# A change to a kernel

A Trainium2 kernel in Tile. Each change is traced through the code before it is run; then its result is given, and at the end why.

## The inputs

From the reference program:

~~~python
D_MODEL = 1024
BATCH = 1
SEQ = 1024
DEPTH = 1
PLE_DIM = 256
GRID_W = 64
H_DIFF = 4
DH_DIFF = 64
DV_DIFF = 2 * DH_DIFF
H_NA = 8
DH_NA = 64
WIN_R = 8
WIN_C = 16
N_BUCKETS = 32
MAX_DIST = 128
Q_BLOCK = 128
W_A = H_DIFF * DV_DIFF
W_B = H_NA * DH_NA
D_MIX = W_A + W_B
SPLITS = (
    2 * H_DIFF * DH_DIFF,
    2 * H_DIFF * DH_DIFF,
    W_A,
    W_A,
    W_B,
    W_B,
    W_B,
    W_B,
)
D_IN = sum(SPLITS)
EPS = 1e-6
NEG = -1e30
kernel_name = "hybrid_diffattn_natten_encoder_layer"
_first_inputs = setup_inputs
_narrow_inputs = setup_inputs
~~~

The reference program's inputs, by name, type and shape:

~~~text
x: float32 [1, 1024, 1024]
p: float32 [1, 1, 1024, 256]
norm_g: float32 [1, 1024]
w_in: float32 [1, 1024, 4096]
w_out: float32 [1, 1024, 1024]
q_norm_a: float32 [1, 64]
k_norm_a: float32 [1, 64]
lam_q1: float32 [1, 64]
lam_k1: float32 [1, 64]
lam_q2: float32 [1, 64]
lam_k2: float32 [1, 64]
subln_g: float32 [1, 128]
t5_bias: float32 [32, 4]
q_norm_b: float32 [1, 64]
k_norm_b: float32 [1, 64]
na_rpb: float32 [1, 8, 15, 31]
w_ple_gate: float32 [1, 1024, 1024]
w_ple_proj: float32 [1, 256, 1024]
~~~

## The kernel

This version passes the check below. Parts that the changes do not touch are left out, as marked.

~~~python
from contextlib import ExitStack
import concourse.bass as bass
import concourse.tile as tile
from concourse import mybir
from concourse._compat import with_exitstack
F32 = mybir.dt.float32
F32R = mybir.dt.float32r
I32 = mybir.dt.int32
AF = mybir.ActivationFunctionType
OP = mybir.AluOpType
DRAM = bass.MemoryType.DRAM
PSUM = bass.MemoryType.PSUM
P = 128
D = 1024
S = 1024
D_IN = 4096
# ... lines 17 to 22 stand in the diff
OSC = 2.0 ** -40
FMAX_SC = 2.0 ** 48 * (1.0 - 2.0 ** -24)
def ap_of(t, off, dims):
    return bass.AP(tensor=t.tensor, offset=t.offset + off, ap=[list(d) for d in dims])
# ... lines 27 to 33 stand in the diff
    psp = ctx.enter_context(tc.tile_pool(name="psp", bufs=1, space=PSUM))
    dr = ctx.enter_context(tc.tile_pool(name="dr", bufs=1, space=DRAM))
    ctx.enter_context(tc.manual_schedule())
    cnt = [0]
    def nm(s):
        cnt[0] += 1
        return f"{s}_{cnt[0]}"
    def T8(shape, dt=F32, n="t8"):
        return sb.tile(shape, dt, name=nm(n), tag="b8", bufs=16)
    def T4(shape, dt=F32, n="t4"):
        return sb.tile(shape, dt, name=nm(n), tag="b4", bufs=8)
# ... lines 45 to 55 stand in the diff
        n = nm(n)
        return sb.tile(shape, dt, name=n, tag=n, bufs=1)
    def PS(shape, n="ps"):
        return psp.tile(shape, F32, name=nm(n), tag="ps", bufs=4)
    def PS2(shape, n="ps2"):
        return psp.tile(shape, F32, name=nm(n), tag="ps2", bufs=2)
    def DT(shape, dt=F32, n="d"):
        n = nm(n)
        return dr.tile(shape, dt, name=n, tag=n, bufs=1)
    def raw(a):
        return a.bitcast(F32) if a.dtype == F32R else a
    def ld(o, i):
        return nc.sync.dma_start(raw(o), raw(i))
    def st(o, i):
        return nc.sync.dma_start(raw(o), raw(i))
    def stp(o, i):
        return nc.gpsimd.dma_start(raw(o), raw(i))
    cast = nc.gpsimd.dma_start
    mm = nc.tensor.matmul
# ... lines 75 to 99 stand in the diff
    G.iota(jp, pattern=[[1, P]], base=0, channel_multiplier=-1)
    idn = CT([P, P], n="idn")
    V.tensor_scalar(idn, jp, 0.0, None, op0=OP.is_equal)
    nhalf = CT([P, 16], n="nhalf")
# ... lines 104 to 126 stand in the diff
        cs = slice(c * 512, c * 512 + 512)
        for k in range(2):
            act(wph[:, k, cs], wpr[:, k, cs], AF.Copy)
            (G if c else V).tensor_tensor(wpl[:, k, cs], wpr[:, k, cs], wph.bitcast(F32)[:, k, cs], op=OP.subtract)
    def warm(n):
        ps = PS([P, P], "warm")
        for i in range(n):
            mm(ps, idn, idn, start=True, stop=True)
    ppd = [DT([P, D], n="ppd") for _ in range(8)]
    phl = {}
    po = {}
    pst = []
# ... lines 139 to 145 stand in the diff
        V.tensor_tensor(l, tp, h.bitcast(F32), op=OP.subtract)
        phl[t] = (h, l)
# ... lines 148 to 154 stand in the diff
            ps = PS([P, 512], "pps")
            for i, (a, w) in enumerate(((h, wph), (l, wph), (h, wpl))):
                for k in range(2):
                    mm(ps, a[:, k], w[:, k, cs], start=(i + k == 0), stop=(i + k == 3))
            if c == 0:
                act(o[:, cs], ps, AF.Copy, scale=0.5)
            else:
                V.tensor_scalar(o[:, cs], ps, 0.5, None, op0=OP.mult)
        if c1 == 2:
            pst.append(lambda: st(ppd[t], o))
# ... lines 165 to 175 stand in the diff
        ss = TS([P, 1], n="xss")
        hat = TA([P, D], n="xhat")
        act(hat, xt, AF.Square, accum_out=ss)
        ms = TS([P, 1], n="xms")
# ... lines 180 to 239 stand in the diff
        sh, sl = qst[0]
        for u in us:
            tp = PS([P, 4, P], "qtp")
            for g in range(4):
                nc.tensor.transpose(tp[:, g], qn[:, u, g * P:(g + 1) * P], idn)
            if n == "qb":
                i0 = lambda r: tp.rearrange("p g (r j c) -> p g r j c", r=2, j=4)[:, :, r]
                sel_ = lambda s, r: s.rearrange("p g (j r c) -> p g j r c", j=4, r=4)[:, :, :, 2 * u + r]
                for r in range(2):
                    act(sel_(sh, r), i0(r), AF.Copy)
                for r in range(2):
                    V.tensor_tensor(sel_(sl, r), i0(r), sel_(sh.bitcast(F32), r), op=OP.subtract)
            else:
                cs = slice(u * P, u * P + P)
                if n[0] == "k":
                    sc = gk[:, 0:1] if n == "ka" else gk[:, 1:2]
                    act(sh[:, :, cs], tp, AF.Copy, scale=sc)
                    V.scalar_tensor_tensor(sl[:, :, cs], tp, sc, sh.bitcast(F32)[:, :, cs],
                                           op0=OP.mult, op1=OP.subtract)
                else:
                    act(sh[:, :, cs], tp, AF.Copy)
                    low = lambda cs=cs, tp=tp: V.tensor_tensor(sl[:, :, cs], tp, sh.bitcast(F32)[:, :, cs],
                                                               op=OP.subtract)
                    if len(us) == 1:
                        zl.append(low)
                    else:
                        low()
        if us[-1] == 1:
            pst.append(lambda: qk_store(n, t0, sh, sl))
    qst = {}
    def qk_store(n, t0, sh, sl):
        for s, d in zip((sh, sl), qkd[n]):
            if n == "qb":
                q4, r0 = t0 // 4, 4 * ((t0 // 2) % 2)
                for g in range(4):
                    st(ap_of(d, g * P * S + q4 * 512 + r0 * 16, [[S, P], [128, 4], [1, 64]]),
# ... lines 276 to 336 stand in the diff
        pr = T15([P, 2, 64], n="lpr")
        V.tensor_tensor(pr, lv[:, 0:4:2], lv[:, 1:4:2], op=OP.mult)
        dt_ = TS([P, 2], n="ldot")
        V.tensor_reduce(dt_, pr, op=OP.add, axis=mybir.AxisListType.X)
        V.tensor_scalar(dt_, dt_, 88.0, None, op0=OP.min)
        ex = TS([P, 2], n="lex")
        act(ex, dt_, AF.Exp)
        lm = TS([P, 1], n="lam")
        V.tensor_tensor(lm, ex[:, 0:1], ex[:, 1:2], op=OP.subtract)
        V.tensor_scalar(lm, lm, LAM_INIT, -1.0, op0=OP.add, op1=OP.mult)
        V.tensor_scalar(nlam, lm, 1e25, -1e25, op0=OP.min, op1=OP.max)
        bt = [T4([4, D], n="bt") for _ in range(2)]
        ps = PS([P, 512], "t5ps")
        mm(ps[:, 0:256], t5t, selt, start=True, stop=True)
        act(bt[0][:, 896:1024], ps[0:4, 0:128], AF.Copy)
        act(bt[1][:, 0:128], ps[0:4, 128:256], AF.Copy)
        V.tensor_copy(bt[0][:, 0:896], ps[0:4, 0:1].to_broadcast([4, 896]))
        V.tensor_copy(bt[1][:, 128:1024], ps[0:4, 255:256].to_broadcast([4, 896]))
        for g in range(2):
            st(btd[:, g * D:(g + 1) * D], bt[g])
    zraw = {}
    zw = {}
    def z_load(col):
        r = T4([P, 8, P], n="zraw")
        ld(r, w_in[:, col:col + P].rearrange("(k q) d -> q k d", q=P))
        zraw[col] = r
    def z_split(col, k0=0, k1=8):
        r = zraw[col]
# ... lines 365 to 376 stand in the diff
    def z_low():
        while zl:
            zl.pop(0)()
    def z_fin():
        while zp:
            zp.pop(0)()
    def z_mm(col, us):
        z_low()
        w = zw[col]
        for hf in range(2):
            a, b = hf * 512, hf * 512 + 512
            ps = PS([P, 512], "zps")
            for kc in range(8):
                mm(ps, w[:, 0, kc], xh(kc, a, b), start=(kc == 0), stop=False)
                mm(ps, w[:, 0, kc], xl(kc, a, b), start=False, stop=False)
                mm(ps, w[:, 1, kc], xh(kc, a, b), start=False, stop=(kc == 7))
                if kc < 7:
                    yield 3
            th = T2([P, 512], n="zth")
            act(th, ps, AF.Tanh, scale=0.5)
            def fin(th=th, ps=ps, hf=hf):
                V.scalar_tensor_tensor(th, th, 1.0, ps, op0=OP.add, op1=OP.mult)
                us[hf] = th
                if col < COL["qb"]:
                    st(uad[(col - COL["za"]) // P][:, hf * 512:hf * 512 + 512], th)
            zp.append(fin)
# ... lines 403 to 405 left out
    kb = {}
    qb = {}
    Rt = {}
    Vw = {}
    def load_k(pr):
        k1 = T8([P, 2, S], F32R, n="K1")
        h, l = qkd["kb"]
        for (dst, s) in ((k1[0:64], h), (k1[64:128], l), (K2[pr % 2][0:64], h)):
            ld(dst, s[pr].rearrange("(h d) s -> d h s", h=2))
        kb[pr] = k1
    def load_q(pr, R):
        q1 = T4([P, 2, 512], F32R, n="Q1")
        h, l = qkd["qb"]
        for (dst, s) in ((q1[0:64], h), (q1[64:128], h), (Q2[R][0:64], l)):
            ld(dst, s[pr, :, R * 512:(R + 1) * 512].rearrange("(h d) s -> d h s", h=2))
        qb[pr, R] = q1
    def load_r(pr):
        r = []
        for h in range(2):
            t = TA([P, 752], n="R")
            ld(t, ap_of(rpbp, (2 * pr + h) * 23 * 48 + 1, [[48, 8], [1, 16], [1, 752]]))
            r.append(t)
        Rt[pr] = r
    def load_v(pr, R, j):
        w = WID[j]
        v = T15([P, 3, P], n="Vw")
        for m in range(3):
            r0 = 4 * R + 4 * m
            ld(v[0:4 * w, m], ap_of(vbd, (r0 * 64 + COL0[j]) * 512 + pr * P, [[64 * 512, 4], [512, w], [1, P]]))
        Vw[pr, R, j] = v
    na = {}
    def na_s(pr, R, j):
        w = WID[j]
        n = 12 * w
        r0 = 4 if R else 0
        pss = PS2([P, 2, 512], "nsp")
        for h in range(2):
            for i, (q, k) in enumerate(((qb[pr, R], kb[pr]), (Q2[R], K2[pr % 2]))):
                kv = k[:, h].rearrange("p (r c) -> p r c", c=64)[:, r0:r0 + 12, COL0[j]:COL0[j] + w]
                mm(pss[:, h, 0:n].rearrange("p (r c) -> p r c", c=w), q[:, h, j * P:(j + 1) * P], kv,
                   start=(i == 0), stop=(i == 1))
        na[pr, R, j] = pss
    def na_e(pr, R, j):
        w = WID[j]
        n = 12 * w
        U0 = 0 if R else 4
        V0 = 8 if j == 0 else 0
        pss = na[pr, R, j]
        s = TA([P, 2, 384], n="nas")
        z = TN([P, 2], n="naz")
        m = TN([P, 2], n="nam")
        na[pr, R, j] = (s, z)
        for h in range(2):
            V.tensor_tensor_reduce(out=s[:, h, 0:n].rearrange("p (r c) -> p r c", c=w),
                                   in0=pss[:, h, 0:n].rearrange("p (r c) -> p r c", c=w),
                                   in1=back(Rt[pr][h][:, :], (15 - U0) * 48 + 31 - V0, [[-48, 12], [-1, w]]),
                                   scale=-1.0, scalar=BIG,
                                   op0=OP.add, op1=OP.min, accum_out=m[:, h:h + 1])
            act(s[:, h, 0:n], s[:, h, 0:n], AF.Exp, bias=m[:, h:h + 1], scale=-1.0, accum_out=z[:, h:h + 1])
    def na_n(pr, R, j):
        n = 12 * WID[j]
        s, z = na[pr, R, j]
        rz = TN([P, 2], n="narz")
        V.reciprocal(rz, z)
        for h in range(2):
            V.tensor_scalar(s[:, h, 0:n], s[:, h, 0:n], rz[:, h:h + 1], None, op0=OP.mult)
    pts = {}
    def na_t(pr, R, j):
        k4 = 4 * WID[j]
        s = na.pop((pr, R, j))[0]
        tp = PS2([P, 2, 512], "ntp")
# ... lines 477 to 484 left out
    def na_pv(pr, R, j):
        k4 = 4 * WID[j]
        r = pts.pop((pr, R, j))
        v = Vw.pop((pr, R, j))
        ps = PS([P, P], "npv")
        for m in range(3):
            for h in range(2):
                mm(ps[64 * h:64 * h + 64], v[0:k4, m, 64 * h:64 * h + 64], r[0:k4, h, m],
# ... lines 493 to 495 left out
    def na_y(pr, R, j):
        ps = pvs.pop((pr, R, j))
        y = T15([P, 8, 16], n="nay")
        view = lambda a: a.rearrange("p (R r j c) -> p R r j c", R=2, r=8, j=4)[:, R, :, j]
        V.tensor_tensor(y, ps.rearrange("p (r c) -> p r c", c=16),
                        ub[pr][R].rearrange("p (r j c) -> p r j c", r=8, j=4)[:, :, j], op=OP.mult)
        if (R, j) == (0, 0):
            ybt[pr] = T8([P, 2, S], F32R, n="yb")
        t = ybt[pr]
        act(view(t[:, 0]), y, AF.Copy)
        G.tensor_tensor(view(t[:, 1]), y, view(t.bitcast(F32)[:, 0]), op=OP.subtract)
        if (R, j) == (1, 3):
            for i in range(2):
# ... lines 509 to 525 stand in the diff
        r = T4([P, D], n="wor")
        ld(r, w_out[half * 512 + kc * P:half * 512 + (kc + 1) * P, :])
        wor[half, kc] = r
    def split_wout(half, kc):
        g, k = divmod(kc, 2)
        if k == 0:
            wo[half, g] = (T8([P, 2, D], F32R, n="woh"), T8([P, 2, D], F32R, n="wol"))
        h, l = wo[half, g]
        sc = sclw[:, half:half + 1]
        r = wor.pop((half, kc))
        act(h[:, k], r, AF.Copy, scale=sc)
        zl.append(lambda: V.scalar_tensor_tensor(l[:, k], r, sc, h.bitcast(F32)[:, k], op0=OP.mult, op1=OP.subtract))
# ... lines 538 to 541 left out
    def load_kd(h):
        k = T8([P, 2, S], F32R, n="K")
        for i in range(2):
            ld(k[64 * i:64 * i + 64], qkd["ka"][i][h].rearrange("(m d) s -> d m s", m=2))
        kd[h] = k
    def load_qd(h, hf):
        r = []
        for i in range(2):
            q = T4([P, 2, 512], F32R, n="Q")
            for g in range(2):
                ld(q[64 * g:64 * g + 64], qkd["qa"][i][h, :, hf * 512:(hf + 1) * 512].rearrange("(m d) s -> d m s", m=2))
            r.append(q)
        qd[h, hf] = r
    def load_vd(h):
        r = []
        for i in range(2):
            v = T4([P, 8, P], F32R, n="V")
            ld(v, vad[i][:, h * P:(h + 1) * P].rearrange("(k q) d -> q k d", q=P))
            r.append(v)
        vd[h] = r
    def load_t(h):
        t = T8([P, 1920], n="T")
        ld(t, ap_of(btd, h * 2048, [[1, P], [1, 1920]]))
# ... lines 565 to 570 left out
    zseq = [("zb", 0), ("zb", 1), ("za", 0), ("zb", 2), ("za", 1), ("zb", 3), ("za", 2), ("za", 3)]
    def z_stream():
        for i, (n, g) in enumerate(zseq):
            col = COL[n] + g * P
            if i + 2 < len(zseq):
                z_load(COL[zseq[i + 2][0]] + zseq[i + 2][1] * P)
            u = {}
            if n == "zb":
                ub[g] = u
# ... lines 580 to 587 stand in the diff
    def fill(n):
        z_low()
        while done[0] < n:
            c = next(zs, None)
            if c is None:
                return
            done[0] += c
    units = [(pr, R, j) for pr in range(4) for R in range(2) for j in range(4)]
    def pre(i):
        if i >= len(units):
            return
        pr, R, j = units[i]
        if j == 0:
            if R == 0:
                load_q(pr, 1)
            elif pr + 1 < 4:
                load_q(pr + 1, 0)
        if (R, j) == (0, 2) and pr + 1 < 4:
            load_k(pr + 1)
        if (R, j) == (1, 2) and pr + 1 < 4:
# ... lines 608 to 679 stand in the diff
    V.memset(sclw[:, 1:2], 0.5)
    yaT = []
    xpd = [DT([P, D], n="xpd") for _ in range(8)]
    def load_yb(t):
        yt = T4([P, 2, 4, P], F32R, n="ybt")
        for i in range(2):
            ld(yt[:, i], ybd[i][:, :, t * P:(t + 1) * P].rearrange("g p s -> p g s"))
        return yt
    def load_xr(t, c):
        xt = T2([P, 512], n="xr")
        ld(xt, x[t * P:(t + 1) * P, c * 512:(c + 1) * 512])
        return xt
    def outb():
# ... lines 693 to 696 left out
        for t in range(8):
# ... lines 698 to 700 left out
            for c in range(2):
                cs = slice(c * 512, c * 512 + 512)
                xt = xn
# ... lines 704 to 706 left out
                for k in range(4):
                    wh, wl = woh[k // 2][:, k % 2, cs], wol[k // 2][:, k % 2, cs]
# ... lines 709 to 726 left out
    def d_s(i, m):
        h, qt = divmod(i, 8)
        hf, u = divmod(qt, 4)
# ... lines 730 to 734 left out
        ps = PS2([P, S], "dsp")
# ... lines 736 to 743 left out
        ps = tls[m]
# ... lines 745 to 747 left out
        V.tensor_tensor_reduce(out=s, in0=ps, in1=back(Td[h][:, :], 1919 - (896 - P * qt), [[-1, S]]), scale=-1.0,
                               scalar=BIG, op0=OP.add, op1=OP.min, accum_out=mx)
# ... lines 750 to 752 left out
        (s1, s2), z = [v[0] for v in sd[i][0]], sd[i][1]
# ... lines 754 to 759 left out
        act(s2, s2, AF.Copy, scale=c)
        G.tensor_tensor(s1, s1, s2, op=OP.add)
    aT = {}
    tps = {}
    def d_t(i, g):
# ... lines 765 to 767 left out
        s1 = sd[i][0][0][0]
# ... lines 769 to 771 left out
        tp = PS([P, 4, P], "dtp")
# ... lines 773 to 794 left out
        ps = pvst[pi][0][:, 0:256]
# ... lines 796 to 801 left out
    def d_pv2(pi):
        pb, ut = pvst[pi]
        ps = pb[:, 0:256]
        oc = T15([P, 256], n="oc")
        V.tensor_tensor(oc, ps, ut, op=OP.mult)
        sq = T15([P, 256], n="osq")
        act(sq, ps, AF.Square, scale=OSC)
        pvst[pi] = (oc, sq)
    fst = {}
    def d_ss(pi):
        oc, sq = pvst[pi]
        ps = PS([P, 512], "dss")
# ... lines 814 to 824 left out
        G.tensor_tensor(t, t, r1, op=OP.mult)
        ind = TS([P, 2], n="ind")
        G.tensor_scalar(ind, t, FMAX_SC, OSC, op0=OP.is_le, op1=OP.mult)
        G.tensor_scalar(t, t, 1.0 / P, EPS * OSC * OSC, op0=OP.mult, op1=OP.add)
        G.tensor_tensor(f, t, nhalf[:, 0:2], op=OP.pow)
        G.tensor_tensor(ind, ind, r1, op=OP.mult)
        G.tensor_tensor(f, f, ind, op=OP.mult)
# ... lines 832 to 835 left out
        ps = pb[:, 0:256].rearrange("p (a b) -> p a b", a=2)
# ... lines 837 to 839 left out
    def d_y(pi):
        h, q2 = divmod(pi, 4)
        oc, _ = pvst.pop(pi)
        ps = fst.pop(pi)[:, 0:256]
        y = T15([P, 256], n="y")
        V.tensor_tensor(y, oc, ps, op=OP.mult)
# ... lines 846 to 867 left out
    def outa(t):
        xt = TA([P, D], n="x1")
# ... lines 870 to 872 left out
        for c in range(2):
            cs = slice(c * 512, c * 512 + 512)
            ps = pss[:, cs]
            for k in range(4):
                yh, yl = yaT[k // 2]
                wh, wl = wo[0, k // 2][0][:, k % 2, cs], wo[0, k // 2][1][:, k % 2, cs]
# ... lines 879 to 881 left out
        V.tensor_tensor(xt, pss, xt, op=OP.add)
        x1[t] = xt
    def x1_trans(t):
        xt = x1[t]
        h = T4([P, 8, P], F32R, n="x1h")
        l = T4([P, 8, P], F32R, n="x1l")
        for g in range(2):
            tp = PS([P, 4, P], "x1p")
# ... lines 890 to 895 left out
    def gate(t):
        h, l = x1T.pop(t)
        xt = x1.pop(t)
        for c in range(2):
            cs = slice(c * 512, c * 512 + 512)
            pp = T2([P, 512], n="ppl")
            ld(pp, ppd[t][:, cs])
            ps = PS([P, 512], "gps")
            for k in range(8):
                wh, wl = wgh[k // 2][:, k % 2, cs], wgl[k // 2][:, k % 2, cs]
# ... lines 906 to 926 left out
    NU = len(units)
    RATE = 10.0
    for i in range(NU + 3):
        if i < NU:
            pre(i + 1)
        if 0 < i <= NU:
            na_t(*units[i - 1])
        if i == 0:
            pass
        elif i < NU:
            na_e(*units[i])
        elif i < NU + 2:
            d_e(0, i - NU)
        fill(6 + RATE * (i + 0.5))
# ... lines 941 to 952 stand in the diff
            na_n(*units[i])
        if i + 1 < NU:
            na_s(*units[i + 1])
        else:
            d_s(*divmod(i + 1 - NU, 2))
        fill(6 + RATE * (i + 1))
        if 0 < i <= NU:
            na_pv(*units[i - 1])
# ... lines 961 to 967 left out
    def filler(i, m):
        z_low()
# ... lines 970 to 1041 left out
def _consts():
# ... lines 1043 to 1047 left out
    sel = np.zeros((32, 2048), np.float32)
    for i, (a, bk) in enumerate(starts):
        e = starts[i + 1][0] if i + 1 < len(starts) else 1024
        sel[bk, a + 1023:e + 1023] = 1.0
    sel[:, :2047] = sel[:, 2046::-1].copy()
    sel = sel[:, 896:1152]
    rows, cols = np.arange(16), np.arange(64)
    rs = np.clip(rows - 4, 0, 8)
# ... lines 1056 to 1063 left out
    for r in range(16):
        for c in range(64):
            oh[rs[r], r // 8, c // 16, r % 8, c % 16] = 1.0
            oh[9 + cs[c], r // 8, c // 16, r % 8, c % 16] = 1.0
    return oh.reshape(64, 1024), pen.reshape(64, 1024), sel
def kernel(**inputs):
    import numpy as np
    import concourse.bacc as _bacc
    from concourse.bass_utils import run_bass_kernel_spmd as _run
    a = {k: np.asarray(v) for k, v in inputs.items()}
    two = lambda n: np.concatenate([a[n][0], a[n][0]])
    rpb = np.zeros((8, 23, 48), a["na_rpb"].dtype)
# ... lines 1076 to 1082 stand in the diff
        "lamv": np.stack([a["lam_q1"][0], a["lam_k1"][0], a["lam_q2"][0], a["lam_k2"][0]]),
        "t5": a["t5_bias"], "rpb": rpb[:, ::-1, ::-1], "w_gate": a["w_ple_gate"][0], "w_ple": a["w_ple_proj"][0],
        "onehot": oh, "pen": pen, "sel": sel,
    }
    r32 = ("onehot", "pen")
    nc = _bacc.Bacc("TRN2", target_bir_lowering=False, num_devices=1)
    arrays, args = {}, []
    for n, v in arr.items():
# ... lines 1091 to 1093 left out
        args.append(nc.dram_tensor(f"in_{n}_dram", v.shape, dt, kind="ExternalInput").ap())
    args.append(nc.dram_tensor("out_0_dram", (S, D), F32, kind="ExternalOutput").ap())
    with tile.TileContext(nc) as tc:
        layer_kernel(tc, *args)
    r = _run(nc, [arrays], core_ids=[0])
    return r.results[0]["out_0_dram"].reshape(1, S, D)
~~~

## The check

Each version is built for the chip and then run in the instruction-level simulator with its race detector on. The run must end, and the outputs must be finite and agree with the reference within bounds. A version can fail by a data race, a semaphore race, a deadlock, NaN or inf, wrong values, a read of memory that it has not written, or a refusal by the build. The simulator fills memory that was never written with NaN and refuses most reads of bytes that still belong to an earlier tile. Tile gives a tile its slot at its first write; tiles of one tag take their slots in the order in which the code first writes them, while other ready work may be reordered; a deadlock over slots is found when the kernel is built.

## Change 1, to the kernel above

~~~diff
--- before.py
+++ after.py
@@ -17,6 +17,7 @@
 EPS = 1e-6
 LAM_INIT = 0.8 - 0.6 * 1.0
 BIG = 3.0e38
+NB2 = 11
 COL = dict(qa=0, ka=512, va=1024, za=1536, qb=2048, kb=2560, vb=3072, zb=3584)
 COL0 = (0, 8, 24, 40)
 WID = (24, 32, 32, 24)
@@ -27,7 +28,7 @@
 def back(t, off, dims):
     return bass.AP(tensor=t.tensor, offset=t.offset + off, ap=[list(t.ap[0])] + [list(d) for d in dims])
 @with_exitstack
-def layer_kernel(ctx, tc, x, p, ngT, w_in, w_out, gains, lamv, t5p, rpbp, w_gate, w_ple,
+def layer_kernel(ctx, tc, x, p, ngr, w_in, w_out, gains, lamv, t5p, rpbp, w_gate, w_ple,
                  onehot, pen, sel, out):
     nc = tc.nc
     sb = ctx.enter_context(tc.tile_pool(name="sb", bufs=1))
@@ -45,11 +46,13 @@
     def TA(shape, dt=F32, n="ta"):
         return sb.tile(shape, dt, name=nm(n), tag="a4", bufs=6)
     def T2(shape, dt=F32, n="t2"):
-        return sb.tile(shape, dt, name=nm(n), tag="b2", bufs=6)
+        return sb.tile(shape, dt, name=nm(n), tag="b2", bufs=NB2)
     def T15(shape, dt=F32, n="t15"):
-        return sb.tile(shape, dt, name=nm(n), tag="b15", bufs=6)
+        return sb.tile(shape, dt, name=nm(n), tag="b2", bufs=NB2)
     def TS(shape, dt=F32, n="ts"):
-        return sb.tile(shape, dt, name=nm(n), tag="sm", bufs=18)
+        return sb.tile(shape, dt, name=nm(n), tag="sm", bufs=16)
+    def T16(shape, dt=F32, n="t16"):
+        return sb.tile(shape, dt, name=nm(n), tag="s16", bufs=5)
     def TN(shape, dt=F32, n="tn"):
         return sb.tile(shape, dt, name=nm(n), tag="nz", bufs=10)
     def CT(shape, dt=F32, n="c"):
@@ -75,25 +78,25 @@
     act = nc.scalar.activation
     V = nc.vector
     G = nc.gpsimd
-    pts_ = {}
-    def load_p(g):
-        pts_[g] = T4([P, 4, 256], n="p")
-        for i in range(2):
-            ld(pts_[g][:, 2 * i:2 * i + 2],
-               p[g * 512 + i * 256:g * 512 + i * 256 + 256, :].rearrange("(t q) d -> q t d", q=P))
+    pt_ = T8([P, 8, 256], n="p")
     wpr = T8([P, 2, D], n="wpr")
     wpv = w_ple.rearrange("(k q) d -> q k d", q=P)
     xts = {}
-    def load_x(t):
-        xts[t] = T4([P, D], n="x")
-        ld(xts[t], x[t * P:(t + 1) * P, :])
+    def load_p(i):
+        ld(pt_[:, 2 * i:2 * i + 2], p[i * 256:i * 256 + 256, :].rearrange("(t q) d -> q t d", q=P))
+    def load_x(i):
+        xt = T8([P, 2, D], n="x")
+        for u in range(2):
+            t = 2 * i + u
+            ld(xt[:, u], x[t * P:(t + 1) * P, :])
+            xts[t] = xt[:, u]
     load_p(0)
     for c in range(2):
         for k in range(2):
             ld(wpr[:, k, c * 512:c * 512 + 512], wpv[:, k, c * 512:c * 512 + 512])
-    ng = CT([P, 8], n="ng")
-    ld(ng, ngT)
     load_x(0)
+    ngb = T8([P, D], n="ngb")
+    ld(ngb, ap_of(ngr, 0, [[0, P], [1, D]]))
     gv = CT([P, 5], n="gv")
     ld(gv, gains)
     jp = T15([P, P], I32, "jp")
@@ -104,23 +107,110 @@
     V.memset(nhalf, -0.5)
     ones = CT([P, 1], n="ones")
     V.memset(ones, 1.0)
+    PAIRS = (("kb", "vb"), ("qb", "ka"), ("va", "qa"))
+    ORDER = (("P1", "P2", "P6", "P7", "P4", "P5", "P3"),) * 2 + (("P1", "P2", "P6", "P5", "P3", "P7", "P4"),)
+    LEFT = dict(P1="A11", P2="A12", P6="S2", P5="S1", P3="S4", P7="S3", P4="A22")
+    RIGHT = {
+        "P1": ((1, 0, 0),),
+        "P2": ((1, 1, 0),),
+        "P6": ((1, 1, 1), (-1, 0, 1), (1, 0, 0)),
+        "P5": ((1, 0, 1), (-1, 0, 0)),
+        "P3": ((1, 1, 1),),
+        "P7": ((1, 1, 1), (-1, 0, 1)),
+        "P4": ((1, 1, 0), (-1, 1, 1), (1, 0, 1), (-1, 0, 0)),
+    }
+    chunks = [(pi, pr_, k) for pi in range(3) for pr_ in ORDER[pi] for k in range(4)]
+    steps = [(pi, pr_, h) for pi in range(3) for pr_ in ORDER[pi] for h in range(2)]
     raws = {}
     wts = {}
-    def load_w(c, i):
-        r = T4([P, 2, 512], n="wraw")
-        ld(r, w_in[i * 256:(i + 1) * 256, c:c + 512].rearrange("(k q) d -> q k d", q=P))
-        raws[c, i] = r
-    def split_w(c, i):
-        r = raws.pop((c, i))
-        if i % 2 == 0:
-            wts[c, i // 2] = (T8([P, 4, 512], F32R, n="wh"), T8([P, 4, 512], F32R, n="wl"))
-        h, l = wts[c, i // 2]
-        for k in range(2):
-            kc = 2 * i + k
-            o = kc % 4
-            act(h[:, o], r[:, k], AF.Copy, scale=ng[:, kc:kc + 1])
-            V.scalar_tensor_tensor(l[:, o], r[:, k], ng[:, kc:kc + 1], h.bitcast(F32)[:, o],
-                                   op0=OP.mult, op1=OP.subtract)
+    t3 = {}
+    SHARED = (0, 1)
+    def w_load(j):
+        if j >= len(chunks):
+            return
+        pi, pr_, k = chunks[j]
+        terms = RIGHT[pr_]
+        if pi in SHARED:
+            terms = {"P7": (), "P4": ((1, 1, 0), (-1, 0, 0))}.get(pr_, terms)
+        ts = []
+        for sg, rh, ch in terms:
+            r = T2([P, 512], n="wraw")
+            c, r0 = COL[PAIRS[pi][ch]], rh * 512 + k * P
+            ld(r, w_in[r0:r0 + P, c:c + 512])
+            ts.append((sg, r))
+        raws[j] = ts
+    def w_sum(j):
+        if j >= len(chunks):
+            return
+        pi, pr_, k = chunks[j]
+        ts = raws[j]
+        if pi in SHARED and pr_ == "P7":
+            raws[j] = t3[pi, k]
+            return
+        if pi in SHARED and pr_ == "P4":
+            ts.insert(1, (-1, t3.pop((pi, k))))
+        if pi in SHARED and pr_ == "P6":
+            (_, r), (_, o), (_, q) = ts
+            G.tensor_tensor(r, r, o, op=OP.subtract)
+            t3[pi, k] = r
+            G.tensor_tensor(q, q, r, op=OP.add)
+            raws[j] = q
+            return
+        r = ts[0][1]
+        for sg, o in ts[1:]:
+            G.tensor_tensor(r, r, o, op=OP.add if sg > 0 else OP.subtract)
+        raws[j] = r
+    def w_split(j):
+        if j >= len(chunks):
+            return
+        r = raws.pop(j)
+        w = T4([P, 2, 512], F32R, n="w")
+        wts[chunks[j]] = w
+        act(w[:, 0], r, AF.Copy)
+        V.tensor_tensor(w[:, 1], r, w.bitcast(F32)[:, 0], op=OP.subtract)
+    psb = {}
+    def step_mm(i, k0, k1):
+        pi, pr_, h = steps[i]
+        new = pr_ in ("P1", "P6", ORDER[pi][3], ORDER[pi][5])
+        if new and k0 == 0:
+            psb[h] = PS2([P, 2, 512], "ips")
+        lh, ll = XA[LEFT[pr_]]
+        for k in range(k0, k1):
+            w = wts[pi, pr_, k]
+            for u in range(2):
+                a = (2 * h + u) * P
+                ps = psb[h][:, u]
+                mm(ps, lh[:, k, a:a + P], w[:, 0], start=(new and k == 0), stop=False)
+                mm(ps, lh[:, k, a:a + P], w[:, 1], start=False, stop=False)
+                mm(ps, ll[:, k, a:a + P], w[:, 0], start=False, stop=(k == 3))
+    U = {}
+    def step_evac(i):
+        pi, pr_, h = steps[i]
+        ps = psb[h]
+        hs = slice(2 * h, 2 * h + 2)
+        if pr_ == "P1":
+            if h == 0:
+                U[0] = T8([P, 4, 512], n="U2")
+            act(U[0][:, hs], ps, AF.Copy)
+            return None
+        if pr_ == "P6":
+            V.tensor_tensor(U[0][:, hs], ps, U[0][:, hs], op=OP.add)
+            return None
+        if pr_ == ORDER[pi][3]:
+            if h == 0:
+                U[1] = T8([P, 4, 512], n="U3")
+            V.tensor_tensor(U[1][:, hs], ps, U[0][:, hs], op=OP.add)
+            return None
+        c = TA([P, 2, 512], n="C")
+        if pr_ == "P2":
+            act(c, ps, AF.Copy)
+        else:
+            V.tensor_tensor(c, ps, U[pr_ == ORDER[pi][5]][:, hs], op=OP.add)
+        ch = {"P2": 0, "P4": 0}.get(pr_, 1)
+        half = 0 if pr_ in ("P2", "P3") else 1
+        if pr_ == ORDER[pi][5]:
+            ch, half = 1, 1
+        return PAIRS[pi][ch], 4 * half + 2 * h, c
     wph = T8([P, 2, D], F32R, n="wph")
     wpl = T8([P, 2, D], F32R, n="wpl")
     def split_ple(c):
@@ -139,7 +229,7 @@
     def ple_t(t):
         tp = PS([P, 2, P], "tp")
         for k in range(2):
-            nc.tensor.transpose(tp[:, k], pts_[t // 4][:, t % 4, k * P:(k + 1) * P], idn)
+            nc.tensor.transpose(tp[:, k], pt_[:, t, k * P:(k + 1) * P], idn)
         h = T15([P, 2, P], F32R, "ph")
         l = T15([P, 2, P], F32R, "pl")
         act(h, tp, AF.Copy)
@@ -148,7 +238,7 @@
     def ple_mm(t, c0=0, c1=2):
         h, l = phl[t]
         if c0 == 0:
-            po[t] = T4([P, D], n="pp")
+            po[t] = TA([P, D], n="pp")
         o = po[t]
         for c in range(c0, c1):
             cs = slice(c * 512, c * 512 + 512)
@@ -165,11 +255,17 @@
     def ple_st():
         while pst:
             pst.pop(0)()
-    xnT = [(T8([P, 2, S], F32R, n="xh"), T8([P, 2, S], F32R, n="xl")) for _ in range(4)]
+    XA = {}
+    a21d = DT([P, 2, 4, 512], F32R, n="a21")
+    def x_tiles(*names):
+        for n in names:
+            XA[n] = (T8([P, 4, 512], F32R, n="xh"), T8([P, 4, 512], F32R, n="xl"))
+    def xq(kc, hf):
+        return XA["A%d%d" % (hf + 1, kc // 4 + 1)]
     def xh(kc, a, b):
-        return xnT[kc // 2][0][:, kc % 2, a:b]
+        return xq(kc, a // 512)[0][:, kc % 4, a % 512:a % 512 + b - a]
     def xl(kc, a, b):
-        return xnT[kc // 2][1][:, kc % 2, a:b]
+        return xq(kc, a // 512)[1][:, kc % 4, a % 512:a % 512 + b - a]
     xhats = {}
     def x_norm(t):
         xt = xts.pop(t)
@@ -180,60 +276,71 @@
         V.tensor_scalar(ms, ss, 1.0 / D, EPS, op0=OP.mult, op1=OP.add)
         rs = TS([P, 1], n="xrs")
         G.tensor_tensor(rs, ms, nhalf[:, 0:1], op=OP.pow)
-        V.tensor_scalar(hat, xt, rs, None, op0=OP.mult)
+        V.scalar_tensor_tensor(hat, xt, rs, ngb, op0=OP.mult, op1=OP.mult)
         xhats[t] = hat
-    def x_trans(t, g0=0, g1=4):
-        hat = xhats[t]
-        for g in range(g0, g1):
-            tp = PS([P, 2, P], "xtp")
-            for k in range(2):
-                kc = 2 * g + k
-                nc.tensor.transpose(tp[:, k], hat[:, kc * P:(kc + 1) * P], idn)
-            h, l = xnT[g]
-            act(h[:, :, t * P:(t + 1) * P], tp, AF.Copy)
-            V.tensor_tensor(l[:, :, t * P:(t + 1) * P], tp,
-                            h.bitcast(F32)[:, :, t * P:(t + 1) * P], op=OP.subtract)
-    def x_trans_all(t):
-        hat = xhats[t]
-        ts = slice(t * P, (t + 1) * P)
-        pt = [PS([P, 4, P], "xta") for _ in range(2)]
+    def split(n, ts, src, low):
+        h, l = XA[n]
+        act(h[:, :, ts], src, AF.Copy)
+        low.tensor_tensor(l[:, :, ts], src, h.bitcast(F32)[:, :, ts], op=OP.subtract)
+    def x_trans(t):
+        hat = xhats.pop(t)
+        u = t % 4
+        ts = slice(u * P, u * P + P)
+        pt = [PS([P, 4, P], "xtp") for _ in range(2)]
         for b in range(2):
             for k in range(4):
                 kc = 4 * b + k
                 nc.tensor.transpose(pt[b][:, k], hat[:, kc * P:(kc + 1) * P], idn)
-        for b in range(2):
-            for g in range(2):
-                act(xnT[2 * b + g][0][:, :, ts], pt[b][:, 2 * g:2 * g + 2], AF.Copy)
-            for g in range(2):
-                V.tensor_tensor(xnT[2 * b + g][1][:, :, ts], pt[b][:, 2 * g:2 * g + 2],
-                                xnT[2 * b + g][0].bitcast(F32)[:, :, ts], op=OP.subtract)
-    def inproj(c, t, ps, k0=0, k1=8):
-        a, b = t * P, t * P + P
-        for kc in range(k0, k1):
-            wh, wl = wts[c, kc // 4]
-            o = kc % 4
-            mm(ps, xh(kc, a, b), wh[:, o], start=(kc == 0), stop=False)
-            mm(ps, xh(kc, a, b), wl[:, o], start=False, stop=False)
-            mm(ps, xl(kc, a, b), wh[:, o], start=False, stop=(kc == 7))
+        if t < 4:
+            split("A11", ts, pt[0], V)
+            split("A12", ts, pt[1], V)
+            return
+        a21 = T2([P, 4, P], n="a21")
+        act(a21, pt[0], AF.Copy)
+        sp = TA([P, 2, 4, P], F32R, n="a21s")
+        act(sp[:, 0], pt[0], AF.Copy)
+        s1 = T2([P, 4, P], n="s1")
+        V.tensor_tensor(s1, pt[1], a21, op=OP.add)
+        split("A22", ts, pt[1], V)
+        f = lambda n, i: XA[n][i].bitcast(F32)[:, :, ts]
+        s2 = T2([P, 4, P], n="s2")
+        G.tensor_tensor(s2, s1, f("A11", 0), op=OP.subtract)
+        G.tensor_tensor(s2, s2, f("A11", 1), op=OP.subtract)
+        split("S2", ts, s2, V)
+        split("S1", ts, s1, V)
+        s4 = T2([P, 4, P], n="s4")
+        G.tensor_tensor(s4, f("A12", 0), s2, op=OP.subtract)
+        G.tensor_tensor(s4, s4, f("A12", 1), op=OP.add)
+        split("S4", ts, s4, V)
+        V.tensor_tensor(sp[:, 1], a21, sp.bitcast(F32)[:, 0], op=OP.subtract)
+        pst.append(lambda: st(a21d[:, :, :, ts], sp))
+        s3 = T2([P, 4, P], n="s3")
+        G.tensor_tensor(s3, f("A11", 0), a21, op=OP.subtract)
+        G.tensor_tensor(s3, s3, f("A11", 1), op=OP.add)
+        split("S3", ts, s3, V)
+    def x_reload():
+        XA["A21"] = (T8([P, 4, 512], F32R, n="xh"), T8([P, 4, 512], F32R, n="xl"))
+        for i in range(2):
+            ld(XA["A21"][i], a21d[:, i])
     qkd = {n: (DT([4, P, S], F32R, n=n + "h"), DT([4, P, S], F32R, n=n + "l")) for n in ("qa", "ka", "qb", "kb")}
     vad = (DT([S, 512], F32R, n="vah"), DT([S, 512], F32R, n="val"))
     vbd = DT([S, 512], n="vb")
     gk = CT([P, 2], n="gk")
     g64 = lambda v: v.rearrange("p u (g d) -> p (u g) d", d=64)
     def qk_norm1(ps):
-        sq = TA([P, 2, 512], n="sq")
-        act(sq, ps, AF.Square)
-        ss = TS([P, 16], n="qss")
-        V.tensor_reduce(ss, g64(sq), op=OP.add, axis=mybir.AxisListType.X)
-        ms = TS([P, 16], n="qms")
+        ss = T16([P, 16], n="qss")
+        for u in range(2):
+            sq = T2([P, 512], n="sq")
+            act(sq, ps[:, u], AF.Square)
+            V.tensor_reduce(ss[:, 8 * u:8 * u + 8], sq.rearrange("p (g d) -> p g d", d=64), op=OP.add,
+                            axis=mybir.AxisListType.X)
+        ms = T16([P, 16], n="qms")
         V.tensor_scalar(ms, ss, 1.0 / 64, EPS, op0=OP.mult, op1=OP.add)
-        rs = TS([P, 16], n="qrs")
+        rs = T16([P, 16], n="qrs")
         G.tensor_tensor(rs, ms, nhalf, op=OP.pow)
         return ps, rs
     def qk_norm2(ps, rs):
-        qn = T4([P, 2, 512], n="qn")
-        V.tensor_tensor(g64(qn), g64(ps), rs[:, :, None].to_broadcast([P, 16, 64]), op=OP.mult)
-        return qn
+        V.tensor_tensor(g64(ps), g64(ps), rs[:, :, None].to_broadcast([P, 16, 64]), op=OP.mult)
     def qk_trans(n, t0, qn, us=(0, 1)):
         if us[0] == 0:
             qst[0] = TA([P, 4, 256], F32R, "sth"), TA([P, 4, 256], F32R, "stl")
@@ -276,61 +383,24 @@
                        s[:, g].rearrange("p (j m) -> p j m", j=4))
             else:
                 st(d[:, :, t0 * P:(t0 + 2) * P].rearrange("g p s -> p g s"), s)
-    def v_evac(n, t0, ps):
+    def v_evac(n, t0, c):
         if n == "vb":
-            v = T4([P, 2, 512], n="vbs")
-            act(v, ps, AF.Copy)
-            pst.append(lambda: st(vbd[t0 * P:(t0 + 2) * P, :].rearrange("(u q) d -> q u d", q=P), v))
+            pst.append(lambda: st(vbd[t0 * P:(t0 + 2) * P, :].rearrange("(u q) d -> q u d", q=P), c))
         else:
-            h = T4([P, 2, 512], F32R, "vah")
-            l = T4([P, 2, 512], F32R, "val")
-            act(h, ps, AF.Copy)
-            V.tensor_tensor(l, ps, h.bitcast(F32), op=OP.subtract)
-            for d, v in zip(vad, (h, l)):
+            h = TA([P, 2, 512], F32R, "vah")
+            act(h, c, AF.Copy)
+            V.tensor_tensor(c, c, h.bitcast(F32), op=OP.subtract)
+            for d, v in zip(vad, (h, c)):
                 pst.append(lambda d=d, v=v: st(d[t0 * P:(t0 + 2) * P, :].rearrange("(u q) d -> q u d", q=P), v))
-    order = ["kb", "vb", "qb", "ka", "va", "qa"]
-    KB = COL["kb"]
-    load_w(KB, 0)
-    load_w(KB, 1)
-    warm(4)
-    ple_t(0)
-    warm(4)
-    split_ple(0)
-    ple_t(1)
-    split_ple(1)
-    load_w(KB, 2)
-    load_x(1)
-    load_w(KB, 3)
-    x_norm(0)
-    ple_mm(0)
-    ple_t(2)
-    split_w(KB, 0)
-    ple_mm(1)
-    ple_t(3)
-    load_x(2)
-    x_trans_all(0)
-    x_norm(1)
-    split_w(KB, 1)
-    ple_mm(2)
-    split_w(KB, 2)
-    x_norm(2)
-    ple_st()
-    load_p(1)
-    load_x(3)
-    ple_mm(3)
-    x_trans_all(1)
-    split_w(KB, 3)
-    ple_st()
-    for i in range(2):
-        V.tensor_scalar(gk[:, i:i + 1], gv[:, 2 * i:2 * i + 1], gv[:, 2 * i + 1:2 * i + 2], 0.125,
-                        op0=OP.mult, op1=OP.mult)
-    lv = T15([P, 4, 64], n="lv")
-    ld(lv, ap_of(lamv, 0, [[0, P], [64, 4], [1, 64]]))
-    t5t = CT([32, P], n="t5t")
-    V.memset(t5t, 0.0)
-    ld(t5t[:, 0:4], t5p)
-    selt = T2([32, 256], n="sel")
-    ld(selt, sel)
+    def lam_loads():
+        lv = T15([P, 4, 64], n="lv")
+        ld(lv, ap_of(lamv, 0, [[0, P], [64, 4], [1, 64]]))
+        t5t = T2([32, P], n="t5t")
+        V.memset(t5t, 0.0)
+        ld(t5t[:, 0:4], t5p)
+        selt = T2([32, 256], n="sel")
+        ld(selt, sel)
+        return lv, t5t, selt
     nlam = CT([P, 1], n="nlam")
     btd = DT([4, 2048], n="btd")
     def lam_and_t5():
@@ -365,12 +435,9 @@
         if k0 == 0:
             zw[col] = T8([P, 2, 8, P], F32R, n="zw")
         w = zw[col]
-        for kc in range(k0, k1):
-            act(w[:, 0, kc], r[:, kc], AF.Copy, scale=ng[:, kc:kc + 1])
+        act(w[:, 0, k0:k1], r[:, k0:k1], AF.Copy)
         def low():
-            for kc in range(k0, k1):
-                V.scalar_tensor_tensor(w[:, 1, kc], r[:, kc], ng[:, kc:kc + 1], w.bitcast(F32)[:, 0, kc],
-                                       op0=OP.mult, op1=OP.subtract)
+            V.tensor_tensor(w[:, 1, k0:k1], r[:, k0:k1], w.bitcast(F32)[:, 0, k0:k1], op=OP.subtract)
         zl.append(low)
     zl = []
     zp = []
@@ -509,17 +576,23 @@
                 stp(ybd[i][pr], t[:, i])
     K2 = []
     Q2 = []
-    def na_consts():
+    def na_consts_k():
         for _ in range(2):
             k = T8([P, 2, S], F32R, n="K2")
             for h in range(2):
                 cast(k[64:128, h], pen)
             K2.append(k)
+    def na_consts_q():
         for R in range(2):
             q = T4([P, 2, 512], F32R, n="Q2")
             for h in range(2):
                 cast(q[64:128, h], onehot[:, R * 512:(R + 1) * 512])
             Q2.append(q)
+    def load_r0():
+        t = T8([P, 2, 752], n="R0")
+        Rt[0] = [t[:, h] for h in range(2)]
+        for h in range(2):
+            ld(t[:, h], ap_of(rpbp, h * 23 * 48 + 1, [[48, 8], [1, 16], [1, 752]]))
     sclw = CT([P, 2], n="sclw")
     wor = {}
     def load_wout(half, kc):
@@ -580,8 +653,8 @@
             k = 0
             for c in z_mm(col, u):
                 k += 1
-                if 8 <= k < 16 and i + 1 < len(zseq):
-                    z_split(COL[zseq[i + 1][0]] + zseq[i + 1][1] * P, k - 8, k - 7)
+                if k in (8, 12) and i + 1 < len(zseq):
+                    z_split(COL[zseq[i + 1][0]] + zseq[i + 1][1] * P, k - 8, k - 4)
                 yield c
     zs = z_stream()
     done = [0]
@@ -608,72 +681,121 @@
             load_r(pr + 1)
         if i + 2 < len(units):
             load_v(*units[i + 2])
-    pend = []
-    for ci, n in enumerate(order):
-        c = COL[n]
-        for t in range(8):
-            if ci == 0 and t + 4 < 8:
-                load_x(t + 4)
-            if ci + 1 < 6:
-                i = t - 3 if ci == 0 else t // 2 if t % 2 == 0 else -1
-                if 0 <= i < 4:
-                    load_w(COL[order[ci + 1]], i)
-            ple_st()
-            if t % 2 == 0:
-                ips = PS2([P, 2, 512], "ips")
-            if ci == 0:
-                for g in range(4):
-                    inproj(c, t, ips[:, t % 2], 2 * g, 2 * g + 2)
-                    if t + 2 < 8 and g > 0:
-                        x_trans(t + 2, g - 1, g if g < 3 else 4)
-                    if g == 1 and t < 4:
-                        ple_t(t + 4)
-                    if g > 1 and t < 4:
-                        ple_mm(t + 4, g - 2, g - 1)
-                    if g == 1 and t + 3 < 8:
-                        x_norm(t + 3)
+    w_load(0)
+    w_load(1)
+    load_p(1)
+    w_load(2)
+    w_load(3)
+    load_x(1)
+    load_p(2)
+    load_p(3)
+    load_x(2)
+    warm(4)
+    ple_t(0)
+    warm(4)
+    split_ple(0)
+    ple_t(1)
+    split_ple(1)
+    x_tiles("A11", "A12", "A22")
+    for j in range(4):
+        w_sum(j)
+    x_norm(0)
+    ple_mm(0)
+    ple_t(2)
+    w_split(0)
+    x_norm(1)
+    ple_mm(1)
+    ple_t(3)
+    w_split(1)
+    x_trans(0)
+    ple_mm(2)
+    ple_st()
+    w_split(2)
+    x_trans(1)
+    x_norm(2)
+    ple_mm(3)
+    ple_st()
+    w_split(3)
+    for j in range(4, 8):
+        w_load(j)
+    for j in range(4, 6):
+        w_sum(j)
+    load_x(3)
+    x_norm(3)
+    for i in range(2):
+        V.tensor_scalar(gk[:, i:i + 1], gv[:, 2 * i:2 * i + 1], gv[:, 2 * i + 1:2 * i + 2], 0.125,
+                        op0=OP.mult, op1=OP.mult)
+    lv, t5t, selt = lam_loads()
+    def s0():
+        ple_t(4)
+        x_trans(2)
+        ple_mm(4)
+        x_norm(4)
+        x_trans(3)
+    def s1():
+        ple_t(5)
+        ple_mm(5)
+        x_norm(5)
+        ple_t(6)
+        ple_t(7)
+    def s2():
+        x_norm(6)
+        ple_mm(6)
+        x_norm(7)
+        ple_mm(7)
+        x_tiles("S1", "S2", "S3", "S4")
+        x_trans(4)
+    def s3():
+        x_trans(5)
+    def s4():
+        x_trans(6)
+        x_trans(7)
+    def n28():
+        x_reload()
+    NA0 = 28
+    hooks = {
+        0: s0, 1: s1, 2: s2, 3: s3, 4: s4,
+        20: lambda: lam_and_t5(),
+        NA0 + 6: x_reload,
+        NA0 + 8: lambda: na_consts_k(),
+        NA0 + 9: lambda: load_k(0),
+        NA0 + 12: lambda: (na_consts_q(), load_q(0, 0), z_load(COL["zb"]), load_r0()),
+        NA0 + 13: lambda: (z_split(COL["zb"], 0, 4), z_split(COL["zb"], 4, 8), load_v(0, 0, 0), load_v(0, 0, 1), pre(0), z_load(COL["zb"] + P)),
+    }
+    fresh = []
+    normed = []
+    for i in range(len(steps) + 2):
+        w_load(8 + 2 * i)
+        if i < len(steps):
+            step_mm(i, 0, 2)
+        ready, normed = normed, []
+        got = step_evac(i - 1) if 0 < i <= len(steps) else None
+        w_split(4 + 2 * i)
+        for n, t0, c, rs in ready:
+            qk_norm2(c, rs)
+        if got:
+            n, t0, c = got
+            if n[0] == "v":
+                v_evac(n, t0, c)
             else:
-                inproj(c, t, ips[:, t % 2])
-                if ci == 5 and t == 7:
-                    na_s(*units[0])
-                    na_e(*units[0])
-            if t % 2 == 0:
-                if pend:
-                    pend.append(qk_norm2(*pend.pop()))
-            else:
-                if pend:
-                    qk_trans(*pend)
-                    pend = []
-                if n[0] == "v":
-                    v_evac(n, t - 1, ips)
-                else:
-                    if ci == 5 and t == 7:
-                        na_n(*units[0])
-                    pend = [n, t - 1, qk_norm1(ips)]
-            if ci + 1 < 6:
-                i = t - 4 if ci == 0 else t // 2 if t % 2 == 1 else -1
-                if 0 <= i < 4:
-                    split_w(COL[order[ci + 1]], i)
-            if ci == 1 and t == 4:
-                lam_and_t5()
-            if ci == 5:
-                z_low()
-                if t == 5:
-                    z_load(COL["zb"] + P)
-                if t == 0:
-                    z_load(COL["zb"])
-                    na_consts()
-                if t == 1:
-                    load_k(0)
-                if t == 2:
-                    z_split(COL["zb"])
-                    load_q(0, 0)
-                if t == 3:
-                    load_r(0)
-                if t == 4:
-                    load_v(0, 0, 0)
-                    load_v(0, 0, 1)
-                    pre(0)
+                normed.append((n, t0, c, qk_norm1(c)[1]))
+        w_load(9 + 2 * i)
+        if i in hooks:
+            hooks[i]()
+        if i < len(steps):
+            step_mm(i, 2, 3)
+        if i == len(steps):
+            na_s(*units[0])
+            na_e(*units[0])
+            na_n(*units[0])
+        for n, t0, c, rs in ready:
+            qk_trans(n, t0, c)
+        w_split(5 + 2 * i)
+        w_sum(6 + 2 * i)
+        w_sum(7 + 2 * i)
+        if i < len(steps):
+            step_mm(i, 3, 4)
+        ple_st()
     z_low()
     ple_st()
     V.tensor_scalar(sclw[:, 0:1], gv[:, 4:5], 0.5 * (1.0 - LAM_INIT), None, op0=OP.mult)
@@ -941,12 +1063,6 @@
         z_fin()
         if 2 <= i <= NU + 1:
             na_y(*units[i - 2])
-        if i == 1:
-            pend.append(qk_norm2(*pend.pop()))
-        if i == 2:
-            qk_trans(*pend, us=(0,))
-        if i == 3:
-            qk_trans(*pend, us=(1,))
         if i == 4:
             ple_st()
         if 0 < i < NU:
@@ -1076,7 +1192,7 @@
     rpb[:, 4:19, 8:39] = a["na_rpb"][0]
     oh, pen, sel = _consts()
     arr = {
-        "x": a["x"][0], "p": a["p"][0, 0], "ngT": a["norm_g"][0].reshape(8, 128).T,
+        "x": a["x"][0], "p": a["p"][0, 0], "ngr": a["norm_g"][0].reshape(1, 1024),
         "w_in": a["w_in"][0], "w_out": a["w_out"][0],
         "gains": np.stack([two("q_norm_a"), two("k_norm_a"), two("q_norm_b"), two("k_norm_b"),
                            a["subln_g"][0]], 1),
~~~

### Trace

1. Hunks in order.
- `NB2 = 11`. The `ngT` argument becomes `ngr`.
- T15 joins tag `b2` (11 slots of 2 KiB). `sm` goes from 18 to 16, and tag `s16` has 5.
- `p` and `x` move to T8, and `ngb` is a broadcast T8.
- A seven-product scheme replaces `load_w/split_w`: `w_load`, `w_sum`, `w_split`, `step_mm`, `step_evac`, touching b2, b4, b8, a4 and `ps2`.
- `po` moves to TA. `xnT` becomes the `XA` quadrants, with A21 spilled to DRAM.
- `x_trans` gains five T2 tiles for t >= 4.
- `qk_norm1/2` and `v_evac` work on C in place.
- `lam_loads` puts `lv`, `t5t`, `selt` in b2.
- `z_split` works on blocks. `na_consts` is split in two. `load_r0` uses T8.
- The main loop has 42 steps with hooks, and the late `pend` tail is gone.

2. Algebra. Do the signs give A·B? P6 is B22-B12+B11, P7 is B22-B12, P5 is B12-B11, and P4 is B21-B22+B12-B11, the negated T4.
- Pairs 0 and 1: P1+P2 is C11; U0=P1+P6; U1=U0+P7; P4 accumulates on P7 and adds U0, giving C21; U1+P5 is C22; P3 accumulates on P5 and adds U0, giving C12.
- Pair 2 swaps the roles of P5 and P7 and also holds.
- The `ch`/`half` selection matches each case. Closed.

3. PSUM. Each `[P,2,512]` tile is two banks, and each u has its own bank. `start=(new and k == 0)` clears one bank; P2 continues with start False on a bank whose bits P1 set. The Trainium skill says a matmul without `first_mm` adds where the bit is set, and that VectorE and ScalarE accesses do not change the bits. `ps2` uses 4 banks and `ps` 4, which makes 8. Step 4 takes a new `psb[0]`; its predecessor's reader, `step_evac(2)`, is at i=3. By the hardware bits, closed.

4. Space in bytes. b8 is 131072, b4 32768, a4 24576, b2 22528, together 210944 (206 KiB). sm 16·32=512, s16 5·64=320, nz 320, idn 512, nhalf 64, and ones, gv, gk, nlam, sclw 32 each =160: 1888 more, or 212832. The limit is about 208 KiB, so next to nothing remains. The old total was 209920+1152+320+512+64+192+512=212672 (ng included in the 192). The visible rise is 160. Unseen constants are left out, so this does not close fully, but it is not shown to overflow.

5. b8. A11, A12, A22, S1..S4 take 14 and U0, U1 take 2, which makes 16. `pt_`, `wph`, `wpl`, `ngb` and the x tiles have their last reads in s2 or earlier, ahead of the first write in `x_trans(4)`. At i=34 A21 finds two free slots, S2's being released by then, and at i=36 K2 takes S1's. At i=37 `load_k(0)` is a 17th tile and waits for step 37's reads of S4. That wait sits on SP, and step 37's chunks 72 to 75 were split by i=35, so PE does not need SP. Closed.

6. b4. At odd i, chunks 2i-2 to 2i+5 are alive, which is 8 of 8. At i=40 there are chunks 80 to 83, two Q2, Q1 and zraw, again 8. At i=41 `pre(0)` and `z_load` take the slots of chunks 80 and 81, already read by `step_mm(41, 0, 2)`. Closed.

7. a4. At i=2 there are hat4..7, po6 and po7, making 6; `sp` takes hat4's slot after its transposes. At i=4 there are C0, C1, sp6, sp7, sth and stl, making 6. Closed.

8. Data readiness. Step 4 reads S2 columns 0..255, written by `x_trans(4)` at i=2 and `x_trans(5)` at i=3. Step 5 reads what `s4` wrote at i=4. A21 is reloaded at i=34, before `z_mm`. GpSimd operands in `x_trans` are SBUF tiles; PSUM is read only by ACT and V. Legal.

9. b2, with 11 slots. In the prelude, chunks 0 to 3 are split and released, and the ple h/l pairs 0 to 3 are read by `ple_mm(0..3)`. `w_load(4..7)` takes 4 (P2 has one term each). `lv`, `t5t`, `selt` take 3, held until hook 20. That is 7 at loop entry.

10. Trip i=0, in code order.
- `w_load(8)`: chunk 8 is P6, with three terms, so 10.
- `w_split(4)` releases one: 9.
- `w_load(9)`: three more tiles would make 12. Two get slots; the third DMA waits.
- Hook `s0` starts with `ple_t(4)`: `h = T15(...)` and `act(h, tp, AF.Copy)`. This h is a b2 tile first written after raw9's third tile, so it waits behind it.
- The only way to the next release is `w_split(5)`, written after the hook. It starts with `act(w[:, 0], r, AF.Copy)` on the same ScalarE queue.

Can another release help? Raw6 and raw7 are released by `w_split` at i=1, and raw8 shrinks only at `w_sum(8)` at the end of i=1. None comes before the hook in code.

11. The cycle in program order is: ACT `h` waits for a slot; the slot goes first to raw9's third tile; that needs raw5 released; raw5's release needs ACT's `w_split(5)`, behind `h`. The Trainium skill states ScalarE's queue is strict FIFO. The build could escape only by moving `w_split(5)` ahead of `h`; the kernel asks for `tc.manual_schedule()`, which points to order as written.

12. Does it get easier? At i=1 raw6, raw7, raw8·3, raw9·3 and lam 3 are 11, then raw10 and raw11 ask for 6 and `ple_t(5)` for 2 more, with `w_sum(8)` and `w_sum(9)` after the hook. At i=2, even after those sums, lam 3, t3 and q of chunk 9, t3 of chunk 8, and six for chunks 10 and 11 make 12; `x_trans(4)` then wants a21, s1 and s2, while `w_split(9)` and `w_sum(10)` come after it. The prologue overbooks at i=0, i=1 and i=2.

13. Is the steady state equally bad? At i=14, `w_load(36)` and `w_load(37)` also overbook, but `qk_trans` takes no b2 tile before `w_split(33)`, so only SP waits. That is tolerable; the trouble is confined to the prologue, where ple and x tiles share b2.

14. Other places. `Rt[0][h][:, :]` keeps partition pitch 1504 and the offset of h. `v_evac` rewrites C in place with the same elements. `qk_norm2` in place is read by the transposes afterwards. `n28` is unused.

15. Weighing. Algebra, banks (by the hardware bits), b8, b4 and a4 hold; space is tight but unproven. The fault met first is the b2 slot cycle at i=0 between raw9's third tile, `ple_t(4)` and `w_split(5)`, repeated at i=1 and i=2. It holds if the build keeps each engine's written order, and disappears only if ready ScalarE work is moved forward. The forecast is a slot deadlock found at build.

Verdict before the run: it deadlocks (chance of passing: 30 in 100).

### Result

The version deadlocked.

~~~text
DeadlockException: Deadlock detected!
Tile wraw_116_375 (needed by I-376, InstDMACopy from kernel.py::71) is waiting for a slot of tag 'b2' of pool 'sb' (bufs=11); all of that tag's slots are held by lv_106_342, sel_108_347, t5t_107_344, wraw_100_327, wraw_109_349, wraw_110_351, wraw_111_353, wraw_114_371, wraw_115_373, wraw_98_323, wraw_99_325.
If the tiles on a line above must be live at the same time, raise bufs= for their tag or give some of them another tag.
  line 1212, in kernel: with tile.TileContext(nc) as tc:
~~~

## Why change 1 failed

Another version passed the same check. Against the failing version (the hunks that bear on the fault; one other is left out):

~~~diff
--- before.py
+++ after.py
@@ -295,29 +296,27 @@
             split("A11", ts, pt[0], V)
             split("A12", ts, pt[1], V)
             return
-        a21 = T2([P, 4, P], n="a21")
+        if "tmp" not in XA:
+            XA["tmp"] = T8([P, 4, 4, P], n="stmp")
+        a21, s1, s2, s4 = [XA["tmp"][:, j] for j in range(4)]
         act(a21, pt[0], AF.Copy)
         sp = TA([P, 2, 4, P], F32R, n="a21s")
         act(sp[:, 0], pt[0], AF.Copy)
-        s1 = T2([P, 4, P], n="s1")
         V.tensor_tensor(s1, pt[1], a21, op=OP.add)
         split("A22", ts, pt[1], V)
         f = lambda n, i: XA[n][i].bitcast(F32)[:, :, ts]
-        s2 = T2([P, 4, P], n="s2")
         G.tensor_tensor(s2, s1, f("A11", 0), op=OP.subtract)
         G.tensor_tensor(s2, s2, f("A11", 1), op=OP.subtract)
         split("S2", ts, s2, V)
         split("S1", ts, s1, V)
-        s4 = T2([P, 4, P], n="s4")
         G.tensor_tensor(s4, f("A12", 0), s2, op=OP.subtract)
         G.tensor_tensor(s4, s4, f("A12", 1), op=OP.add)
         split("S4", ts, s4, V)
         V.tensor_tensor(sp[:, 1], a21, sp.bitcast(F32)[:, 0], op=OP.subtract)
         pst.append(lambda: st(a21d[:, :, :, ts], sp))
-        s3 = T2([P, 4, P], n="s3")
-        G.tensor_tensor(s3, f("A11", 0), a21, op=OP.subtract)
-        G.tensor_tensor(s3, s3, f("A11", 1), op=OP.add)
-        split("S3", ts, s3, V)
+        G.tensor_tensor(a21, f("A11", 0), a21, op=OP.subtract)
+        G.tensor_tensor(a21, a21, f("A11", 1), op=OP.add)
+        split("S3", ts, a21, V)
     def x_reload():
         XA["A21"] = (T8([P, 4, 512], F32R, n="xh"), T8([P, 4, 512], F32R, n="xl"))
         for i in range(2):
@@ -404,6 +403,7 @@
     nlam = CT([P, 1], n="nlam")
     btd = DT([4, 2048], n="btd")
     def lam_and_t5():
+        lv, t5t, selt = lam_in
         pr = T15([P, 2, 64], n="lpr")
         V.tensor_tensor(pr, lv[:, 0:4:2], lv[:, 1:4:2], op=OP.mult)
         dt_ = TS([P, 2], n="ldot")
@@ -716,16 +716,14 @@
     ple_mm(3)
     ple_st()
     w_split(3)
-    for j in range(4, 8):
+    for j in range(4, 6):
         w_load(j)
-    for j in range(4, 6):
         w_sum(j)
     load_x(3)
     x_norm(3)
     for i in range(2):
         V.tensor_scalar(gk[:, i:i + 1], gv[:, 2 * i:2 * i + 1], gv[:, 2 * i + 1:2 * i + 2], 0.125,
                         op0=OP.mult, op1=OP.mult)
-    lv, t5t, selt = lam_loads()
     def s0():
         ple_t(4)
         x_trans(2)
@@ -755,6 +753,7 @@
     NA0 = 28
     hooks = {
         0: s0, 1: s1, 2: s2, 3: s3, 4: s4,
+        18: lambda: lam_in.extend(lam_loads()),
         20: lambda: lam_and_t5(),
         NA0 + 6: x_reload,
         NA0 + 8: lambda: na_consts_k(),
@@ -762,10 +761,10 @@
         NA0 + 12: lambda: (na_consts_q(), load_q(0, 0), z_load(COL["zb"]), load_r0()),
         NA0 + 13: lambda: (z_split(COL["zb"], 0, 4), z_split(COL["zb"], 4, 8), load_v(0, 0, 0), load_v(0, 0, 1), pre(0), z_load(COL["zb"] + P)),
     }
-    fresh = []
+    lam_in = []
     normed = []
     for i in range(len(steps) + 2):
-        w_load(8 + 2 * i)
+        w_load(6 + 2 * i)
         if i < len(steps):
             step_mm(i, 0, 2)
         ready, normed = normed, []
@@ -779,7 +778,7 @@
                 v_evac(n, t0, c)
             else:
                 normed.append((n, t0, c, qk_norm1(c)[1]))
-        w_load(9 + 2 * i)
+        w_load(7 + 2 * i)
         if i in hooks:
             hooks[i]()
         if i < len(steps):
~~~

Tag `b2` has `NB2 = 11` slots. At loop entry seven are held: `w_load(j)` for chunks 4 to 7, plus `lv`, `t5t` and `sel`, which `lam_and_t5` reads only at hook 20. At i=0 `w_load(8)` is a P6 chunk with three terms, making 10. `w_split(4)` frees one, leaving 9. `w_load(9)` needs three more. Two fit, and the third is `wraw_116_375`.

The eleven holders in the message match: three lam tiles, chunks 5 to 7 (98 to 100), chunk 8 (109 to 111) and two of chunk 9 (114, 115). The next release is `w_split(5)`, written after the hook. Hook `s0` begins with `ple_t(4)`, whose `h = T15(...)` also needs a `b2` slot behind tile 116, and whose `act(h, tp, AF.Copy)` precedes `w_split(5)`'s `act`. That second half is likely; the message names only the waiting tile.

The rule is the stated one: slots go in the order of first writes. The repair cures it. Loads run two chunks later (`w_load(6 + 2 * i)`, `w_load(7 + 2 * i)`) and the lam tiles arrive at hook 18, so i=0 peaks at 5. `stmp` takes the `x_trans` temporaries out of `b2`, which matters at i=2.

On a chip. The build stops while the instructions are being ordered, so no program exists and nothing reaches a chip.

The trace in hindsight. The forecast was right. Steps 9 to 11 decided it: seven tiles at entry, 10, 9, then the third tile of chunk 9 refused. The message names exactly that tile and those eleven holders. Step 13 is false. Step 11 guessed from `tc.manual_schedule()` that the written order is kept; the failure supports this. Step 4 left space open over unprinted constants; the passing version keeps these tags and builds. Step 13's "confined to the prologue" rests on i=14 alone, and a count of i=37 contradicts it. Chunks 78 and 79 hold one tile each and the P4 chunks 80 and 81 hold four each, which is 10. `w_load(82)` asks for four more and `w_split(78)` frees only one. The `sq = T2(...)` of `qk_norm1` (P3 gives `qa`) then stands behind the last tiles of chunk 82. The next releases are `w_split(79)`, behind that `act` on ScalarE, and `w_sum(80)`, behind the `pow` of `qk_norm1` on GpSimd. That is the same kind of cycle; it was not run, and the later loads of the repair remove it too. Step 3 settled accumulation across a `stop` by hardware bits and did not ask about a builder's or simulator's group check. One hunk of the passing version is not printed (the line numbers show one line added before `x_trans`), and whether its absence would fail was not run. The overbooking named at i=1 and i=2 was also not run; in the passing version only the i=2 load still overbooks, with no later `b2` tile in the hook.

To carry over. When tile tags are merged or loads are prefetched deeper under a manual schedule, count the live slots per loop trip in code order, including tiles held for a late reader. For the first tile that does not fit, check that its releasing instruction is not written behind another first write of that same tag on its own engine or on one that it depends on.
